# A change to a kernel

A Trainium2 kernel in Tile. Each change is traced through the code before it is run; then its result is given, and at the end why.

## The inputs

From the reference program:

~~~python
D_MODEL = 1024
BATCH = 1
SEQ = 2048
DEPTH = 1
DEC_BATCH = 8
DEC_SEQ = 1
PAST_LEN = 512
PAGE_SIZE = 128
D_MIX = D_MODEL
D_ATT = D_MIX // 2
D_CHK = D_MIX - D_ATT
HEAD_DIM = 64
N_HEADS = D_ATT // HEAD_DIM
CHUNK = 128
CH_GROUP = 128
N_GROUPS = D_CHK // CH_GROUP
Q_BLOCK = 128
EPS = 1e-6
SCALE = HEAD_DIM ** -0.5
SPLIT_IDX = (D_ATT, 2 * D_ATT, 3 * D_ATT, 3 * D_ATT + N_HEADS, 4 * D_ATT + N_HEADS,
             4 * D_ATT + N_HEADS + D_CHK, 4 * D_ATT + N_HEADS + 2 * D_CHK)
D_IN = 4 * D_ATT + N_HEADS + 3 * D_CHK
kernel_name = 'hymba_fox_chunk_gmlp_decode_step'
_drawn_inputs = setup_inputs
def setup_inputs(seed: int = 0) -> dict:
    key = jax.random.key(seed)
    ks = jax.random.split(key, 16)
    f32 = jnp.float32
    n_pages = PAST_LEN // PAGE_SIZE
    n_used = DEC_BATCH * n_pages
    n_phys = n_used + (n_used + 3) // 4
    nrm = jax.random.normal
    x_prompt = nrm(ks[0], (BATCH, SEQ, D_MODEL), f32)
    x_sample = nrm(ks[1], (DEC_BATCH, DEC_SEQ, D_MODEL), f32)
    cache_k = nrm(ks[2], (DEPTH, n_phys, PAGE_SIZE, N_HEADS, HEAD_DIM), f32)
    cache_v = nrm(ks[3], (DEPTH, n_phys, PAGE_SIZE, N_HEADS, HEAD_DIM), f32)
    cache_logf = jax.nn.log_sigmoid(3.0 + nrm(ks[4], (DEPTH, n_phys, PAGE_SIZE, N_HEADS), f32))
    page_table = jax.random.permutation(ks[5], n_phys)[:n_used].reshape(DEC_BATCH, n_pages).astype(jnp.int32)
    g_norm = 1.0 + 0.02 * nrm(ks[6], (DEPTH, D_MODEL), f32)
    w_in = nrm(ks[7], (DEPTH, D_MODEL, D_IN), f32) * D_MODEL ** -0.5
    b_f = 3.0 + 0.5 * nrm(ks[8], (DEPTH, N_HEADS), f32)
    g_q = 1.0 + 0.02 * nrm(ks[9], (DEPTH, HEAD_DIM), f32)
    g_k = 1.0 + 0.02 * nrm(ks[10], (DEPTH, HEAD_DIM), f32)
    g_v = 1.0 + 0.02 * nrm(ks[11], (DEPTH, D_CHK), f32)
    w_s = nrm(ks[12], (DEPTH, N_GROUPS, CHUNK, CHUNK), f32) * CHUNK ** -0.5
    b_s = 1.0 + 0.1 * nrm(ks[13], (DEPTH, N_GROUPS, CHUNK), f32)
    w_out = nrm(ks[14], (DEPTH, D_MIX, D_MODEL), f32) * D_MIX ** -0.5
    return {'x_prompt': x_prompt, 'x_sample': x_sample, 'cache_k': cache_k, 'cache_v': cache_v,
            'cache_logf': cache_logf, 'page_table': page_table, 'g_norm': g_norm, 'w_in': w_in,
            'b_f': b_f, 'g_q': g_q, 'g_k': g_k, 'g_v': g_v, 'w_s': w_s, 'b_s': b_s, 'w_out': w_out}
def setup_inputs(seed=0):
    import zlib
    import numpy as np
    out = dict(_drawn_inputs(seed))
    spreads = {}
    factors = {'cache_logf': 3.08, 'g_norm': 2.721, 'g_q': 25.047, 'g_v': 7.463}
    for name, (base, spread) in spreads.items():
        noise = np.random.default_rng([zlib.crc32(name.encode()), seed]).standard_normal(out[name].shape)
        drawn = base * np.exp(spread * noise) if base else spread * noise
        out[name] = __import__('jax').numpy.asarray(drawn.astype(out[name].dtype))
    for name, factor in factors.items():
        out[name] = (out[name] * factor).astype(out[name].dtype)
    return out
~~~

## The kernel

This version passes the check below. Parts that the changes do not touch are left out, as marked.

~~~python
from contextlib import ExitStack
from itertools import chain
import concourse.bass as bass
import concourse.tile as tile
from concourse import bass_utils, mybir
from concourse.masks import make_identity
from concourse._compat import with_exitstack
F32 = mybir.dt.float32
F32R = mybir.dt.float32r
BF16 = mybir.dt.bfloat16
I32 = mybir.dt.int32
AF = mybir.ActivationFunctionType
ALU = mybir.AluOpType
AX = mybir.AxisListType
PSUM = bass.MemoryType.PSUM
DRAM = bass.MemoryType.DRAM
P = 128
SEQ = 2048
D = 1024
KT = D // P
NT = SEQ // P
NH = 8
HD = 64
NG = 4
EPS = 1e-6
SCALE = HD ** -0.5
BIG = 1e30
DB = 8
NPG = 4
D_IN = 3592
OQ, OK, OV, OF = 0, 512, 1024, 1536
OZA, OU, OGV, OZC = 1544, 2056, 2568, 3080
NCP = 2
FILL = 0.50
FILL7 = 0.95
FLAG = 7000.0
WOLAG = 9000.0
WOSTEP = 1500.0
OLAG = 9000.0
GTLAG = 8000.0
STLAG = 5000.0
STLAST = 2500.0
SLAG = 3000.0
LAG = 6400.0
AVB = 8
WK = 11
FGAP = 1500.0
NSC = 2
NTP = 3
NAV = 2
UNITS = [(h, c) for h in range(6) for c in range(4)] + [(6, 0), (6, 1), (6, 2), (7, 0), (6, 3), (7, 1), (7, 2), (7, 3)]
AHEAD = 0.8
QLEAD = 6
PRE = 1.2
DEC = (3300, 15000, 26000, 14000)
DSTART = 1
DGATE = 6000.0
OAHEAD = 3
KORDER = (4, 5, 6, 7, 0, 1, 2, 3)
WOENG = ('act',)
OFIRST = 2
PAIRS = (14,)
KSTART = 8
PACE = 800.0
SSTART = 10000.0
NBET = 2
GLAG = 2500.0
RLAG = 2800.0
LAG2 = [0.0] * 14 + [1500.0, 6000.0]
TLAG = 1300.0
TLAG0 = 1300.0
ACLAG = 5000.0
@with_exitstack
def hymba_step(ctx, tc, x_prompt, x_sample, cache_k, cache_v, cache_logf, page_table, g_norm, w_in,
# ... lines 75 to 95 left out
    const = ctx.enter_context(tc.tile_pool(name="const", bufs=1))
    big = ctx.enter_context(tc.tile_pool(name="big", bufs=16))
    med = ctx.enter_context(tc.tile_pool(name="med", bufs=11))
    wk = ctx.enter_context(tc.tile_pool(name="wk", bufs=WK))
    sm = ctx.enter_context(tc.tile_pool(name="sm", bufs=12))
    dr = ctx.enter_context(tc.tile_pool(name="dr", bufs=1, space=DRAM))
    cnt = [0]
    def tname(t):
        cnt[0] += 1
        return f"{t}_{cnt[0]}"
    def s8(dt=F32, t="s8"):
        return big.tile([P, 2048], dt, tag="s8", name=tname(t))
    def s4(dt=F32, t="s4"):
        return med.tile([P, D], dt, tag="s4", name=tname(t))
    def raw2():
        return med.tile([P, 512], F32, tag="raw", bufs=3, name=tname("raw"))
    def s2(dt=F32, t="s2"):
        return wk.tile([P, 512], dt, tag="t2", name=tname(t))
    def small(n):
        return sm.tile([P, 8], F32, tag="sm", name=tname("sm"))[:, :n]
    pool_of = {}
    def bank(tag, n=512):
        pool, bufs = pool_of[tag]
        return pool.tile([P, n], F32, tag=tag, bufs=bufs, name=tname(tag))
    class Pe:
        clock = 0.0
        waiting = []
# ... lines 123 to 125 left out
    def pe(ns):
        Pe.clock += ns
    def later(ns, fn):
        Pe.given += 1
        Pe.waiting.append((Pe.clock + ns, Pe.given, fn))
        Pe.waiting.sort(key=lambda w_: w_[:2])
    def give():
        seen, last = len(nc.cur_bb.bb.instructions), Pe.last
        Pe.waiting.pop(0)[2]()
        for i in nc.cur_bb.bb.instructions[seen:] if last is not None else ():
            if i.engine != mybir.EngineType.PE:
                tc.add_manual_dep(i, last.name, mybir.DependencyInfo(mybir.DependencyClass.NoSync,
                                                                     mybir.DependencyReason.DATA), reason="given late")
    def pump(all_=False):
        while Pe.waiting and (all_ or Pe.waiting[0][0] <= Pe.clock):
            give()
        if not all_ and Pe.clock >= Pe.side:
            m = next(mgen)
            mdone[0] += m
            Pe.side = Pe.clock + PACE if mdone[0] < AHEAD * MT else 1e12
        if not all_ and Pe.clock >= Pe.decode:
            Pe.decode = Pe.clock + (next(Pe.steps, None) or 1e12)
    def mm(out, lhsT, rhs, start, stop, ns):
        Pe.last = nc.tensor.matmul(out, lhsT, rhs, start=start, stop=stop).ins
        pe(ns)
    def transpose(out, in_, idn):
        Pe.last = nc.tensor.transpose(out, in_, idn).ins
        pe(109)
    ctx.enter_context(tc.manual_schedule(engines={mybir.EngineType.PE}))
    zero1 = const.tile([P, 1], F32, name="zero1")
    nc.vector.memset(zero1, 0.0)
    nc.scalar.activation(sm.tile([P, 8], F32, tag="sm", name="junk0")[:, :1], zero1, AF.Square, bias=zero1)
    ident = const.tile([P, P], F32, name="ident")
    make_identity(nc, ident)
    identb = const.tile([P, P], BF16, name="identb")
# ... lines 161 to 165 left out
    maskb = const.tile([P, 2, P], BF16, name="maskb")
# ... lines 167 to 172 left out
    mhalf = const.tile([P, 8], F32, name="mhalf")
    nc.gpsimd.memset(mhalf, -0.5)
    pt_sb = const.tile([1, DB * NPG], I32, name="pt_sb")
    gT = const.tile([P, KT], F32, name="gT")
    nc.scalar.dma_start(gT, g_norm[0].rearrange("(k p) -> p k", p=P), allow_slow_non_contiguous=True)
    gqk = const.tile([P, 2, HD], F32, name="gqk")
    bfb = const.tile([P, NH], F32, name="bfb")
    gvT = const.tile([P, NG], F32, name="gvT")
    bsb = const.tile([P, NG, P], F32, name="bsb")
    w00 = const.tile([DB, NG], F32, name="w00")
    fz_all = const.tile([P, NT, NH], F32, name="fz_all")
    last = const.tile([NH, 4], F32, name="last")
    wst = s4(F32R, "wst").rearrange("s (g t) -> s g t", g=NG)
    hTs = const.tile([P, KT, 40], F32R, name="hTs")
    qk_hi = dr.tile([2 * 512, SEQ], F32, name="qk_hi")
    qk_lo = dr.tile([2 * 512, SEQ], F32, name="qk_lo")
    v_st = dr.tile([NH, P, NT, HD], F32, name="v_st")
    mixT = dr.tile([512, SEQ], F32, name="mixT")
    gm = dr.tile([NT, P, KT, P], F32, name="gm")
    zT = dr.tile([512, SEQ], F32, name="zT")
    aT = dr.tile([512, SEQ], F32, name="aT")
    kx = dr.tile([NH, 4, SEQ], F32, name="kx")
    rT = dr.tile([NH, SEQ], F32, name="rT")
    p_s = dr.tile([DB, D_IN], F32, name="p_s")
    q_s = dr.tile([DB, 512], F32, name="q_s")
    kept = dr.tile([P, 512], F32, name="kept")
    mrow = dr.tile([NH, 2, SEQ], F32, name="mrow")
    tiny = dr.tile([3, DB, NH], F32, name="tiny")
    def rstd_of(ss, n, rows, inv_n):
        r = small(n)[:rows]
        nc.gpsimd.tensor_scalar(r, ss, inv_n, EPS, op0=ALU.mult, op1=ALU.add)
        nc.gpsimd.tensor_tensor(r, r, mhalf[:rows, :n], op=ALU.pow)
        return r
    def split(hi, lo, src, eng):
        if eng == "act":
            nc.scalar.copy(hi, src)
        elif eng == "dve":
            nc.vector.tensor_copy(hi, src)
        else:
            nc.gpsimd.tensor_scalar(hi, src, 1.0, 0.0, op0=ALU.mult, op1=ALU.add)
        nc.vector.tensor_tensor(lo, src, hi.bitcast(F32), op=ALU.subtract)
    def split_weights(hi, lo, src, g, eng):
        if eng == "act":
            nc.scalar.activation(hi, src, AF.Copy, scale=g)
        else:
            nc.gpsimd.tensor_scalar(hi, src, g, 0.0, op0=ALU.mult, op1=ALU.add)
        nc.vector.scalar_tensor_tensor(lo, src, g, hi.bitcast(F32), op0=ALU.mult, op1=ALU.subtract)
# ... lines 220 to 257 left out
    def norm_tile(xa, xv, rows=P):
        nc.sync.dma_start(xv, xa)
        junk = wk.tile([P, D], BF16, tag="t2", name=tname("junk"))[:rows]
        ss = small(1)[:rows]
        nc.scalar.activation(junk, xv, AF.Square, bias=zero1[:rows], accum_out=ss)
        r = rstd_of(ss, 1, rows, 1.0 / D)
        nc.vector.tensor_scalar(xv, xv, r, None, op0=ALU.mult)
        return xv
    xpair = {}
    def norm_prompt(i):
        if i < NT - 4:
            if i % 2 == 0:
                xpair[i // 2] = s8(t="xp")
            xv = xpair[i // 2][:, (i % 2) * D:(i % 2 + 1) * D]
        else:
            xv = s4(t="xt")
        return norm_tile(x[i * P:(i + 1) * P], xv)
# ... lines 275 to 288 left out
    def turn_sample(hv):
        pt = bank("tp")
        for k in range(KT):
            transpose(pt[:, k * DB:(k + 1) * DB], hv[:, k * P:(k + 1) * P], ident[:DB, :DB])
        p3 = pt[:, :KT * DB].rearrange("p (k t) -> p k t", k=KT)
        nc.vector.memset(hTs.bitcast(F32), 0.0)
        split(hTs[:, :, 0:DB], hTs[:, :, 32:32 + DB], p3, "act")
    def together(*gens):
        gens = list(gens)
        while gens:
            for g in list(gens):
                if next(g, None) is None:
                    gens.remove(g)
                else:
                    pump()
    def tok_products(unit, n, i):
        t = slice((i % 4) * P, (i % 4 + 1) * P)
        po = bank("acc")
        for k in range(KT):
            wh, wl = unit[k]
            hi, lo = (a[:, k % 4, t] for a in hT[i // 4][k // 4])
            mm(po[:, :n], hi, wh, k == 0, False, n * 0.422)
            mm(po[:, :n], hi, wl, False, False, n * 0.422)
            mm(po[:, :n], lo, wh, False, k == KT - 1, n * 0.422)
            yield 1
        return po
    def sample_products(unit, n, segs):
        po = bank("acc")
# ... lines 317 to 324 left out
        c0 = 0
# ... lines 326 to 328 left out
    def norm_factors(src, n, width, rows=P):
        sq = s2(t="sq")[:rows, :n * width]
        nc.scalar.activation(sq, src, AF.Square, bias=zero1[:rows])
        ss = small(n)[:rows]
        nc.vector.tensor_reduce(ss, sq.rearrange("p (n d) -> p n d", n=n), axis=AX.X, op=ALU.add)
        return rstd_of(ss, n, rows, 1.0 / width)
    def scaled(src, r, n, width, rows=P):
        o = s2(t="nrm")[:rows]
        ov = o[:, :n * width].rearrange("p (n d) -> p n d", n=n)
        nc.vector.tensor_tensor(ov, src.rearrange("p (n d) -> p n d", n=n),
                                r.unsqueeze(2).to_broadcast([rows, n, width]), op=ALU.mult)
        return o, ov
    def mul_g(ov, a, b, gap, width, rows=P):
        nc.vector.tensor_tensor(ov[:, a:b], ov[:, a:b], gap.unsqueeze(1).to_broadcast([rows, b - a, width]),
                                op=ALU.mult)
    def qkv_tile(u, unit, i):
        po = yield from tok_products(unit, 392 if u == 3 else 384, i)
# ... lines 346 to 363 left out
                def turn():
                    pt = bank("tp")
                    for j in range(m // 2):
                        transpose(pt[:, j * P:(j + 1) * P], o[:, j * P:(j + 1) * P], ident)
                    hi, lo = s2(F32R, "qkh")[:, :cols], s2(F32R, "qkl")[:, :cols]
                    split(hi, lo, pt[:, :cols], "act")
                    for src, dst in ((hi, qk_hi), (lo, qk_lo)):
                        nc.sync.dma_start(dst[f0:f0 + cols, t0:t0 + P].rearrange("(j p) t -> p j t", p=P),
                                          src.rearrange("p (j t) -> p j t", t=P).bitcast(F32))
# ... lines 373 to 385 left out
        po = yield from tok_products(unit, 512, i)
        r = norm_factors(po, NG, P)
        hi, lo = s2(F32R, "gvh"), s2(F32R, "gvl")
        def scale():
            o, _ = scaled(po, r, NG, P)
            split(hi, lo, o, "act")
# ... lines 392 to 409 left out
    def feat_steps(po, unit, f0, cp):
        for k in range(KT):
            wh, wl = unit[k]
            a, b = wh[:, f0:f0 + P], wl[:, f0:f0 + P]
            hi, lo = (t[:, k % 4] for t in hT[cp][k // 4])
            mm(po, a, hi, k == 0, False, 216)
            mm(po, a, lo, False, False, 216)
            mm(po, b, hi, False, k == KT - 1, 216)
            yield 648
    def twice_silu(po):
        th, sz = s2(t="th"), s2(t="sz")
        nc.scalar.activation(th, po, AF.Tanh, bias=zero1, scale=0.5)
        nc.vector.scalar_tensor_tensor(sz, th, 1.0, po, op0=ALU.add, op1=ALU.mult)
        return sz
    def cols_of(t, f, cp):
        return t[f * P:(f + 1) * P, cp * 512:(cp + 1) * 512]
    def gm_of(k, c):
        return gm[4 * c:4 * c + 4, :, k].rearrange("j p t -> p j t")
    def by_tiles(t):
        return t.rearrange("p (j t) -> p j t", j=4)
    def u_steps(unit, f0, f, cp, tag, mx):
        nc.sync.dma_start(mx, cols_of(mixT, f, cp))
        po = bank(tag)
        yield from feat_steps(po, unit, f0, cp)
        nc.vector.scalar_tensor_tensor(mx, mx, 0.5, po, op0=ALU.mult, op1=ALU.mult)
    def zc_steps(unit, f0, f, cp, tag, mx):
        po = bank(tag)
        yield from feat_steps(po, unit, f0, cp)
        sz = twice_silu(po)
        nc.gpsimd.tensor_tensor(mx, mx, sz, op=ALU.mult)
        nc.sync.dma_start(gm_of(4 + f, cp), by_tiles(mx))
    def za_steps(unit, f0, f, cp, tag):
        po = bank(tag)
        yield from feat_steps(po, unit, f0, cp)
        nc.sync.dma_start(cols_of(zT, f, cp), twice_silu(po))
    def gates():
# ... lines 446 to 453 left out
        def step():
            if next(steps, 1) is None:
                later(GLAG, step)
            else:
                nc.sync.dma_start(lf_out.rearrange("(n p) h -> p n h", p=P), lf3, allow_slow_non_contiguous=True)
                later(3000, turn)
        def turn(b=0):
# ... lines 461 to 467 left out
            nc.vector.tensor_copy(last[:, b:b + 1], cs[:, 511:512])
            def parts():
                ch, cl = s2(F32R, "ch")[:NH], s2(F32R, "cl")[:NH]
                split(ch, cl, cs, "act")
                for r, t in enumerate((ch, cl)):
                    nc.sync.dma_start(kx[:, r, b * 512:(b + 1) * 512], t.bitcast(F32))
                if b < 3:
                    turn(b + 1)
            later(GLAG, parts)
        later(GLAG, step)
    B = DB
    BH = DB * NH
    am_s = dr.tile([B, D], F32, name="am_s")
    z_s = dr.tile([B, 512], F32, name="z_s")
    o_s = dr.tile([B, NPG, NH * 576], F32, name="o_s")
    def silu2(z):
        th = s2(t="th")[:B]
        nc.scalar.activation(th, z, AF.Tanh, bias=zero1[:B], scale=0.5)
        nc.vector.scalar_tensor_tensor(th, th, 1.0, z, op0=ALU.add, op1=ALU.mult)
        return th
    def from_ps(o, n=512):
        t = s2(t="ps")[:B, :n]
        nc.sync.dma_start(t, p_s[:, o:o + n])
        return t
    def decode_gate():
        gvb = s2(t="gvb")[:B]
        gvp = from_ps(OGV)
        nc.sync.dma_start(gvb, g_v[0].partition_broadcast(B))
        yield DGATE
        r = norm_factors(gvp, NG, P, rows=B)
        yield DGATE
        gvn, _ = scaled(gvp, r, NG, P, rows=B)
        nc.vector.tensor_tensor(gvn, gvn, gvb, op=ALU.mult)
        nc.sync.dma_start(gvs_out, gvn)
        u_, zc_ = from_ps(OU), from_ps(OZC)
        m2 = s2(t="m2")[:B]
        m3 = m2.rearrange("p (g c) -> p g c", g=NG)
        nc.vector.tensor_tensor(m3, gvn.rearrange("p (g c) -> p g c", g=NG),
                                w00.unsqueeze(2).to_broadcast([B, NG, P]), op=ALU.mult)
        nc.vector.tensor_tensor(m3, m3, bsb[:B, :, 0:1].to_broadcast([B, NG, P]), op=ALU.add)
        yield DGATE
        nc.vector.scalar_tensor_tensor(m2, m2, 0.5, u_, op0=ALU.mult, op1=ALU.mult)
        nc.vector.tensor_tensor(m2, m2, silu2(zc_), op=ALU.mult)
        nc.sync.dma_start(am_s[:, 512:], m2)
        za_ = from_ps(OZA)
        yield DGATE
        nc.sync.dma_start(z_s, silu2(za_))
# ... lines 515 to 544 left out
    dmas = [None, None]
    def page_loads(b, gs, jobs):
        prev = dmas.pop(0)
        for g in gs:
            at = pt_sb[0:1, b * NPG + g:b * NPG + g + 1]
            with (tc.issue_after(prev.ins) if prev is not None else ExitStack()):
                reg = nc.sync.value_load(at, min_val=0, max_val=n_phys - 1)
            for src, dst in jobs:
                ins = nc.sync.dma_start(dst(g), src[bass.ds(reg, 1)].rearrange("o p f -> (o p) f"))
        dmas.append(ins)
    def gates_and_scores(t):
        return (t[:, i * NPG * BH:(i + 1) * NPG * BH].rearrange("p (n m) -> p n m", n=NPG) for i in range(2))
    def decode_scores():
        keep = s2(t="keep")
        lfp, sc = gates_and_scores(keep)
# ... lines 560 to 571 left out
    def decode_attention():
        keep = s8(t="keep")
        nc.sync.dma_start(keep[:, :512], kept)
        lfp, sc = gates_and_scores(keep)
        prT = keep[:, 512:896].rearrange("p (n m) -> p n m", n=NPG)
        nc.vector.memset(prT[:, :, BH:], 0.0)
        own = small(8)[:BH]
        nc.sync.dma_start(own[:, 0:1], tiny[0].rearrange("b (h o) -> (b h) o", o=1))
        nc.sync.dma_start(own[:, 1:2], tiny[1].rearrange("b (h o) -> (b h) o", o=1))
        yield 8000
        one, lfT, cc = (s2(t=t)[:BH] for t in ("one", "lfT", "cc"))
        nc.vector.memset(one, 1.0)
        pt = bank("tp")
        for g in range(NPG):
            transpose(pt[:BH, g * P:(g + 1) * P], lfp[:, g], ident)
        nc.scalar.copy(lfT, pt[:BH])
        nc.vector.tensor_tensor_scan(cc, one, lfT, 0.0, op0=ALU.mult, op1=ALU.add)
        pt = bank("tp")
        for g in range(NPG):
            transpose(pt[:BH, g * P:(g + 1) * P], sc[:, g], ident)
        lg = s2(t="lg")[:BH]
        nc.vector.tensor_tensor(lg, cc, pt[:BH], op=ALU.add)
        nc.vector.tensor_tensor(own[:, 0:1], own[:, 0:1], own[:, 1:2], op=ALU.add)
        nc.vector.tensor_tensor(own[:, 0:1], own[:, 0:1], cc[:, 511:512], op=ALU.add)
        nc.vector.tensor_reduce(own[:, 2:3], lg, axis=AX.X, op=ALU.min)
        nc.vector.tensor_tensor(own[:, 2:3], own[:, 2:3], own[:, 0:1], op=ALU.min)
        yield DGATE
        nc.scalar.activation(lg, lg, AF.Exp, bias=own[:, 2:3], scale=-1.0, accum_out=own[:, 3:4])
        nc.scalar.activation(own[:, 4:5], own[:, 0:1], AF.Exp, bias=own[:, 2:3], scale=-1.0)
        yield DGATE
        nc.vector.tensor_tensor(own[:, 5:6], own[:, 3:4], own[:, 4:5], op=ALU.add)
        nc.vector.reciprocal(own[:, 6:7], own[:, 5:6])
        nc.vector.tensor_scalar(lg, lg, own[:, 6:7], None, op0=ALU.mult)
        nc.vector.tensor_tensor(own[:, 7:8], own[:, 4:5], own[:, 6:7], op=ALU.mult)
        nc.sync.dma_start(tiny[2].rearrange("b (h o) -> (b h) o", o=1), own[:, 7:8])
        yield DEC[1]
        pt = bank("tp")
        for g in range(NPG):
            transpose(pt[:, g * BH:(g + 1) * BH], lg[:, g * P:(g + 1) * P], ident[:BH, :BH])
        nc.scalar.copy(prT[:, :, :BH], pt[:, :NPG * BH].rearrange("p (n m) -> p n m", n=NPG))
        for b in range(B):
            hs = slice(b * NH, (b + 1) * NH)
            vb = s8(t="vb").rearrange("p (g f) -> p g f", g=NPG)
            page_loads(b, range(NPG), [(cv, lambda g: vb[:, g])])
            def summed(b=b, vb=vb):
                po = bank("tp")
                for g in range(NPG):
                    mm(po[g * 32:(g + 1) * 32], prT[:, g, b * NH:b * NH + 32], vb[:, g], True, True, 216)
                t = s2(t="ob")
                nc.scalar.copy(t, po)
                decoded[0] += 1
                for g in range(NPG):
                    nc.sync.dma_start(o_s[b, g, :NH * 512].rearrange("(n f) -> n f", n=NH), t[g * 32:g * 32 + NH])
            later(DEC[3], summed)
            yield DEC[2]
    def decode_out():
        am = s4(t="am")[:B]
        a2 = am[:, :512]
        nc.sync.dma_start(am[:, 512:], am_s[:, 512:])
        prs = small(NH)[:B]
        nc.sync.dma_start(prs, tiny[2])
        v_ = from_ps(OV)
        o4, ob, zb = s8(t="o4")[:B], s2(t="ob")[:B], s2(t="zb")[:B]
        nc.sync.dma_start(o4.rearrange("b (g n d) -> b g n d", g=NPG, n=NH),
                          o_s.rearrange("b g (n x) -> b g n x", n=NH)[:, :, :, :HD])
        nc.sync.dma_start(zb, z_s)
        xys = s4(t="xys")[:B]
        nc.sync.dma_start(xys, xs)
        yield
        nc.vector.tensor_tensor(a2.rearrange("p (n d) -> p n d", n=NH), v_.rearrange("p (n d) -> p n d", n=NH),
                                prs.unsqueeze(2).to_broadcast([B, NH, HD]), op=ALU.mult)
        nc.vector.tensor_reduce(ob, o4.rearrange("b (g f) -> b f g", g=NPG), axis=AX.X, op=ALU.add)
        nc.vector.tensor_tensor(a2, a2, ob, op=ALU.add)
        nc.vector.scalar_tensor_tensor(a2, a2, 0.5, zb, op0=ALU.mult, op1=ALU.mult)
        yield
        yield from out_sample(am, xys)
    def out_sample(am, xys):
        pt = bank("tp")
# ... lines 650 to 668 left out
    def fill_weights(o, pair=None):
        hi, lo = (t.rearrange("p (k f) -> p k f", k=KT) for t in pair or (s4(F32R, "fh"), s4(F32R, "fl")))
        got = []
        def halves(half, raw):
            for k in range(4):
                kk = 4 * half + k
                nc.gpsimd.tensor_scalar(raw[:, k], raw[:, k], gT[:, kk:kk + 1], 0.0, op0=ALU.mult, op1=ALU.add)
            sl = slice(4 * half, 4 * half + 4)
            nc.gpsimd.tensor_scalar(hi[:, sl], raw, 1.0, 0.0, op0=ALU.mult, op1=ALU.add)
            nc.gpsimd.tensor_tensor(lo[:, sl], raw, hi[:, sl].bitcast(F32), op=ALU.subtract)
            got.extend((hi[:, k], lo[:, k]) for k in range(4 * half, 4 * half + 4))
        for half in range(2):
# ... lines 681 to 687 left out
        nxt = first.pop()
# ... lines 689 to 701 left out
                    yield from za_steps(unit, 0, f, cp, "fl")
                elif n % 3 == 1:
                    mxs[cp] = s2(t="mxu")
                    yield from u_steps(unit, 0, f, cp, "fl", mxs[cp])
                else:
                    yield from zc_steps(unit, 0, f, cp, "fl", mxs.pop(cp))
                yield 0
        while min(len(unit) for unit in units) < KT:
# ... lines 710 to 712 left out
            yield from u_steps(units[0], 0, f, cp, "fl", mx)
            yield 0
            yield from zc_steps(units[1], 0, f, cp, "fl", mx)
# ... lines 716 to 721 left out
    def fillers():
        yield from filler()
        load_out_weights(1)
        yield from out_tiles()
    fgen = fillers()
    debt, hold = [0.0], [0.0]
    def fill(ns):
        debt[0] += ns
        while debt[0] > 0 and Pe.clock >= hold[0]:
            got = next(fgen, None)
            if got is None or got < 0:
                debt[0] = 0.0
                return
            if got == 0:
                hold[0] = Pe.clock + FGAP
            debt[0] -= got
    def load_keys(h):
        k2 = s8(F32R, "k2")
        b = 512 + h * HD
        nc.sync.dma_start(k2[:HD].bitcast(F32), qk_hi[b:b + HD])
        nc.sync.dma_start(k2[HD:HD + 4].bitcast(F32), kx[h])
        return dict(h=h, k2=k2)
    def load_values(hd):
        k1 = s8(F32R, "k1")
        h = hd["h"]
        b = 512 + h * HD
        nc.sync.dma_start(k1[:HD].bitcast(F32), qk_hi[b:b + HD])
        nc.sync.dma_start(k1[HD:].bitcast(F32), qk_lo[b:b + HD])
        vst = s4(t="vst").rearrange("p (n e) -> p n e", e=HD)
        nc.sync.dma_start(vst, v_st[h])
        hd.update(k1=k1, vst=vst)
    def pieces(nk):
        n = (nk + 511) // 512
        if nk % n == 0 and (nk // n) % 2 == 0 and nk // n >= 256:
            return [(a * (nk // n), nk // n) for a in range(n)]
        return [(a * 512, min(512, nk - a * 512)) for a in range(n)]
    def load_queries(h, c):
        while (h, c) not in shifted:
            if next(mgen, None) is None:
                give()
            pump()
        t = s4(F32R, "q2")
        a, cs = h * HD, slice(c * 512, (c + 1) * 512)
        nc.sync.dma_start(t[:HD, :512].bitcast(F32), qk_hi[a:a + HD, cs])
        nc.sync.dma_start(t[HD:, :512].bitcast(F32), qk_hi[a:a + HD, cs])
        nc.sync.dma_start(t[:HD, 512:].bitcast(F32), qk_lo[a:a + HD, cs])
        nc.sync.dma_start(t[HD:HD + 2, 512:].bitcast(F32), kx[h, 2:4, cs])
        nc.sync.dma_start(t[HD + 2:HD + 4, 512:].bitcast(F32), mrow[h, :, cs])
        return t
    def load_hi(h, c):
        t = s4(F32R, "q1")
        a, cs = h * HD, slice(c * 1024, (c + 1) * 1024)
        nc.sync.dma_start(t[:HD].bitcast(F32), qk_hi[a:a + HD, cs])
        nc.sync.dma_start(t[HD:HD + 2].bitcast(F32), kx[h, 2:4, cs])
        return t
    def maxima(hd):
        h = hd["h"]
        nxt = qhi.pop() if qhi else load_hi(h, 0)
        for c in range(2):
            q = nxt
            for i in range(8 * c, 8 * c + 8):
                if i == 2:
                    nxt = load_hi(h, 1)
                if i == 10 and h + 1 < NH:
                    qhi.append(load_hi(h + 1, 0))
                cut = pieces((i + 1) * P)
                if i % 4 == 0:
                    part = sm.tile([P, 4, len(cut)], F32, tag="mn", bufs=3, name=tname("mn"))
                for n, (c0, m) in enumerate(cut):
                    sp = bank("tp")[:, :m]
                    end = n == len(cut) - 1
                    mm(sp, q[:HD + 2, (i % 8) * P:(i % 8 + 1) * P], hd["k2"][:HD + 2, c0:c0 + m], True, not end,
                       max(m, 256) * 0.422)
                    if end:
                        mm(sp[:, m - P:], identb, maskb[:, 0], False, True, 56)
                    nc.vector.tensor_reduce(part[:, i % 4, n:n + 1], sp, axis=AX.X, op=ALU.min)
                    yield m * 0.422
                if i % 4 == 3:
                    shifts(h, i // 4, part)
    shifted = set()
    qhi = []
    def shifts(h, c, part):
        mx = sm.tile([P, 2, 4], F32R, tag="mx", bufs=2, name=tname("mx"))
        if c:
            m4 = small(4)
            nc.vector.tensor_reduce(m4, part, axis=AX.X, op=ALU.min)
        else:
            m4 = part[:, :, 0]
        nc.vector.tensor_scalar(mx[:, 0], m4, -1.0, None, op0=ALU.mult)
        nc.vector.scalar_tensor_tensor(mx[:, 1], m4, -1.0, mx[:, 0].bitcast(F32), op0=ALU.mult, op1=ALU.subtract)
        def turn():
            pt = bank("tp")
            transpose(pt[:8, :P], mx.rearrange("p r n -> p (r n)").bitcast(F32), ident)
            t = s2(t="mt")[:8, :P]
            nc.scalar.copy(t, pt[:8, :P])
            def store():
                for r in range(2):
                    nc.sync.dma_start(mrow[h, r, c * 512:(c + 1) * 512].rearrange("(n p) -> n p", p=P), t[4 * r:4 * r + 4])
                shifted.add((h, c))
            later(3500, store)
        later(SLAG, turn)
    avq = []
    def run_av(keep):
        while len(avq) > keep:
            avq.pop(0)()
    due = {}
    nt = [0]
    qload = {}
    def flush(slot, fn=None):
        if slot in due and fn in (None, due[slot]):
            due.pop(slot)()
    def values(at):
        h, c = UNITS[at]
        hd, q, acc, st = heads[h], qload.pop((h, c)), accs[at % 2], {}
        for kt in range(4 * c + 4):
            if kt == max(0, 4 * c + 4 - QLEAD) and at + 1 < len(UNITS):
                qload[UNITS[at + 1]] = load_queries(*UNITS[at + 1])
            n0 = max(0, kt - 4 * c) * P
            ns = max(512 - n0, 256) * 0.422
            sp = bank("sc")
            ks = slice(kt * P, (kt + 1) * P)
            mm(sp[:, n0:], hd["k1"][:, ks], q[:, n0:512], True, False, ns)
            if kt >= 4 * c:
                mm(sp[:, n0:n0 + P], identb, maskb[:, 1], False, False, 56)
            mm(sp[:, n0:], hd["k2"][:HD + 4, ks], q[:HD + 4, 512 + n0:], False, True, ns)
            if kt == 0:
                flush(at % 2)
            p = ring[nt[0] % len(ring)]
            nt[0] += 1
            nc.scalar.activation(p[:, n0:], sp[:, n0:], AF.Exp, bias=zero1, scale=-1.0)
            if kt == 0 or kt == 2 and c:
                p0 = p
# ... lines 854 to 862 left out
            else:
                nc.gpsimd.tensor_tensor(acc[:, n0:], acc[:, n0:], p[:, n0:], op=ALU.add)
                if kt == 4 * c + 1:
                    nc.gpsimd.tensor_tensor(acc, acc, accd, op=ALU.add)
            def step(kt=kt, p=p, n0=n0, acc=acc, c=c, st=st, at=at):
                if kt == 0:
                    st["av"] = bank("av")
                av, fin = st["av"], kt == 4 * c + 3
                e = kt % 2
                mm(av[e * HD:(e + 1) * HD, n0:], hd["vst"][:, kt], p[:, n0:], kt < 2, kt >= 4 * c + 2,
                   (512 - n0) * 0.844)
                if fin:
                    t = s2(t="at")
                    nc.scalar.copy(t[:HD], av[HD:])
                    nc.vector.tensor_tensor(t[:HD], t[:HD], av[:HD], op=ALU.add)
                    later(STLAG if h < NH - 2 else STLAST, lambda: nc.sync.dma_start(aT[h * HD:(h + 1) * HD, c * 512:(c + 1) * 512], t[:HD]))
                    def add_up():
                        pt = bank("tp")
                        for j in range(4):
                            transpose(pt[:, j * P:(j + 1) * P], acc[:, j * P:(j + 1) * P], ident)
                        rs = small(4)
                        nc.vector.tensor_reduce(rs, pt.rearrange("p (j k) -> p j k", j=4), axis=AX.X, op=ALU.add)
                        nc.vector.reciprocal(rs, rs)
                        def done():
                            pt = bank("tp")
                            transpose(pt[:4, :P], rs, ident)
                            t = s2(t="rt")[:4, :P]
                            nc.scalar.copy(t, pt[:4, :P])
                            def store():
                                nc.sync.dma_start(rT[h, c * 512:(c + 1) * 512].rearrange("(n p) -> n p", p=P), t)
                                if h % 2:
                                    later(STLAST, lambda: gate(h // 2, c))
                            later(STLAG if h < NH - 2 else STLAST, store)
                        later(2000, done)
                    due[at % 2] = add_up
                    later(ACLAG, lambda: flush(at % 2, add_up))
            avq.append(step)
            if kt % AVB == AVB - 1 or kt == 4 * c + 3:
                run_av(0)
            yield 2 * ns + (512 - n0) * 0.844
    MT = 17408 * 0.422
    VT = 17408 * 0.422 * 4
    heads = {}
    def all_maxima():
        for h in range(NH):
            yield from maxima(heads[h])
            if h + 1 < NH:
                load_values(heads[h + 1])
    wo_hl = {}
    def load_out_weights(f):
        tiles = []
        def load(n, k):
            if n % 2 == 0:
                tiles.append(s8(F32R, "wo"))
            t = tiles[-1]
            hi, lo = (t[:, (2 * (n % 2) + r) * 512:(2 * (n % 2) + r + 1) * 512] for r in range(2))
            raw = raw2()
            nc.sync.dma_start(raw, wo[k * P:(k + 1) * P, f * 512:(f + 1) * 512])
            def parts():
                split(hi, lo, raw, WOENG[n % len(WOENG)])
                wo_hl[k, f] = hi, lo
            later(WOLAG, parts)
        for n, k in enumerate(KORDER):
            later(n * WOSTEP, lambda n=n, k=k: load(n, k))
    def gate(k, c):
        a, z, r = s2(t="ga"), s2(t="gz"), s2(t="gr")
        cs = slice(c * 512, (c + 1) * 512)
        nc.sync.dma_start(z, cols_of(zT, k, c))
        nc.sync.dma_start(a, cols_of(aT, k, c))
        for o in range(2):
            nc.sync.dma_start(r[o * HD:(o + 1) * HD], rT[2 * k + o, cs].partition_broadcast(HD))
        def products():
            nc.gpsimd.tensor_tensor(z, z, r, op=ALU.mult)
            nc.vector.scalar_tensor_tensor(a, a, 0.5, z, op0=ALU.mult, op1=ALU.mult)
            later(STLAG if k < NH // 2 - 1 else STLAST, stores)
        def stores():
            nc.sync.dma_start(gm_of(k, c), by_tiles(a))
            if k == NH // 2 - 1:
                finished[0] += 1
                for i in range(OFIRST if finished[0] == 1 else 0):
                    prepare(i)
        later(GTLAG, products)
    def out_inputs(i):
        g, xy = s4(t="g"), s4(t="xy")
        nc.sync.dma_start(g, gm[i].rearrange("p k t -> p (k t)"))
        nc.sync.dma_start(xy, x[i * P:(i + 1) * P])
        got = {}
        def parts():
            am = s8(F32R, "am")
            hi, lo = (am[:, r * D:(r + 1) * D] for r in range(2))
            split(hi, lo, g, "act")
            hi, lo = (t.rearrange("p (k t) -> p k t", k=KT) for t in (hi, lo))
            got.update(hi=hi, lo=lo, xy=xy)
        later(OLAG, parts)
        return got
    def out_products(i, hi, lo, xy, tags):
        for f in range(2):
            fs = slice(f * 512, (f + 1) * 512)
            po = bank(tags[f])
            for n, k in enumerate(KORDER):
                wh, wl = wo_hl[k, f]
                mm(po, hi[:, k], wh, n == 0, False, 216)
                mm(po, hi[:, k], wl, False, False, 216)
                mm(po, lo[:, k], wh, False, n == KT - 1, 216)
                yield 648
            nc.vector.tensor_tensor(xy[:, fs], xy[:, fs], po, op=ALU.add)
            yield 0
            if i == NT - 1:
                nc.scalar.dma_start(y[i * P:(i + 1) * P, fs], xy[:, fs])
        if i < NT - 1:
            nc.scalar.dma_start(y[i * P:(i + 1) * P], xy)
    finished = [0]
    ins = {}
    def prepare(i):
        if i < NT and i not in ins and finished[0] > i // 4:
            ins[i] = out_inputs(i)
    last_phase = [False]
    def out_tiles():
        gs = None
        for i in range(NT):
            while i not in ins or not ins[i] or len(wo_hl) < 2 * KT:
                prepare(i)
                if last_phase[0]:
                    give()
                else:
                    yield -1
            for n in range(1, OAHEAD + 1):
                prepare(i + n)
            if i == 8:
                for _ in Pe.steps:
                    pass
                while decoded[0] < B:
                    give()
                gs = decode_out()
            if gs is not None and i < 12:
                next(gs, None)
            yield from out_products(i, **ins.pop(i), tags=("sc", "av") if last_phase[0] else ("fl", "fl"))
    mgen = all_maxima()
    mdone = [0.0]
    SEGS = [[(0, 384)], [(384, 384)], [(768, 384)], [(1152, 392)],
            [(OGV, 512)], [(OU, 256), (OZC, 256)], [(OU + 256, 256), (OZC + 256, 256)], [(OZA, 512)]]
    WID = [sum(m for _, m in s) for s in SEGS]
    order = [3, 0, 1, 2, 4, 5, 6, 7]
    with ExitStack() as p1:
        psa = p1.enter_context(tc.tile_pool(name="psa", bufs=2, space=PSUM, reuse_waits="tile"))
        pool_of.update(acc=(psa, 4), tp=(psa, 2), pm=(psa, 2))
        normd = {0: norm_prompt(0)}
        raws = [s8(t="wraw") for _ in range(2)]
        units = {order[0]: load_unit(SEGS[order[0]], [raws[k // 4][:, (k % 4) * 512:(k % 4 + 1) * 512]
                                                      for k in range(KT)],
                                     lambda: turn_tile(0, normd.pop(0)))}
        normd[1] = norm_prompt(1)
# ... lines 1015 to 1028 left out
        def mix_weights():
            wsp = bank("tp")
            for g in range(NG):
                transpose(wsp[:, g * P:(g + 1) * P], wsr[:, g * P:(g + 1) * P], ident)
            wsp3 = wsp.rearrange("s (g t) -> s g t", g=NG)
            split(wst[:, :, :P], wst[:, :, P:], wsp3, "act")
# ... lines 1035 to 1089 left out
    psb = ctx.enter_context(tc.tile_pool(name="psb", bufs=1, space=PSUM, reuse_waits="tile"))
    pool_of.update(sc=(psb, NSC), tp=(psb, NTP), av=(psb, NAV), fl=(psb, 1))
# ... lines 1092 to 1096 left out
    Pe.side = 1e12
    while mdone[0] < AHEAD * MT:
        c = next(mgen)
        mdone[0] += c
        fill(c * PRE)
        pump()
    qload[UNITS[0]] = load_queries(*UNITS[0])
    vdone = 0.0
    for at, (h, c) in enumerate(UNITS):
        if c == 0 and h < NH - 1:
            heads[h + 1] = load_keys(h + 1)
        if (h, c) == (DSTART, 0):
            Pe.decode, Pe.steps = Pe.clock, chain(decode_gate(), decode_attention())
        dose = FILL if at < len(UNITS) - 3 else FILL7
        for v in values(at):
            vdone += v
            fill(v * dose)
            pump()
            while mdone[0] / MT < min(vdone / VT + AHEAD, NH):
                m = next(mgen, None)
                if m is None:
                    mdone[0] = NH * MT
                    break
                mdone[0] += m
                fill(m * dose)
                pump()
    run_av(0)
    hold[0] = 0.0
    last_phase[0] = True
# ... lines 1126 to 1128 left out
    for i in list(nc.cur_bb.bb.instructions)[seen:]:
        if i.engine == mybir.EngineType.PE:
            last = i
        elif i.engine == mybir.EngineType.SP and last is not None:
            tc.add_manual_dep(i, last.name, mybir.DependencyInfo(mybir.DependencyClass.NoSync,
                                                                 mybir.DependencyReason.DATA), reason="given late")
_INS = ['x_prompt', 'x_sample', 'cache_k', 'cache_v', 'cache_logf', 'page_table', 'g_norm', 'w_in',
        'b_f', 'g_q', 'g_k', 'g_v', 'w_s', 'b_s', 'w_out']
_OUTS = [((1, 2048, 1024), 'float32'), ((8, 1, 1024), 'float32'), ((1, 1, 2048, 8, 64), 'float32'),
         ((1, 1, 2048, 8, 64), 'float32'), ((1, 1, 2048, 8), 'float32'), ((1, 8, 1, 8, 64), 'float32'),
         ((1, 8, 1, 8, 64), 'float32'), ((1, 8, 1, 8), 'float32'), ((1, 8, 1, 4, 128), 'float32')]
def kernel(**inputs):
# ... lines 1141 to 1147 left out
    for name in _INS:
        a = _np.ascontiguousarray(inputs[name])
        arrays[f"in_{name}_dram"] = a
        args.append(nc.dram_tensor(f"in_{name}_dram", a.shape, _mybir.dt.from_np(a.dtype), kind="ExternalInput").ap())
    for i, (shape, dtype) in enumerate(_OUTS):
        dt = _mybir.dt.from_np(_np.dtype(dtype))
        args.append(nc.dram_tensor(f"out_{i}_dram", shape, dt, kind="ExternalOutput").ap())
# ... lines 1155 to 1159 left out
~~~

## The check

Each version is built for the chip and then run in the instruction-level simulator with its race detector on. The run must end, and the outputs must be finite and agree with the reference within bounds. A version can fail by a data race, a semaphore race, a deadlock, NaN or inf, wrong values, a read of memory that it has not written, or a refusal by the build. The simulator fills memory that was never written with NaN and refuses most reads of bytes that still belong to an earlier tile. Tile gives a tile its slot at its first write; tiles of one tag take their slots in the order in which the code first writes them, while other ready work may be reordered; a deadlock over slots is found when the kernel is built. The race detector takes semaphore waits and drains, with what follows from them, as order. Queue order serves between TensorE's matmuls and transposes, except in the row-tile case below; on another engine it does not order a compute instruction's write after an earlier compute instruction's read, whatever the distance. It also counts as data races, when nothing orders them, two engines on one PSUM bank and 32-partition quadrant, reads included; two matmuls from different row tiles of one tiling mode into one bank and quadrant; and two Pool instructions in which different Q7 cores both read or both write the same 16 partitions, the cores being counted from each operand's start partition. A wait on an engine's compute instruction covers its earlier compute instructions. Most reads of SBUF or PSUM bytes last written under another tensor's name are refused, padding included.

## Change 1, to the kernel above

~~~diff
--- before.py
+++ after.py
@@ -37,7 +37,10 @@
 WOLAG = 9000.0
 WOSTEP = 1500.0
 OLAG = 9000.0
-GTLAG = 8000.0
+GTLAG = 4000.0
+OLAG0 = 5000.0
+RTLAG = 1500.0
+NDENSE = 4
 STLAG = 5000.0
 STLAST = 2500.0
 SLAG = 3000.0
@@ -48,11 +51,11 @@
 NSC = 2
 NTP = 3
 NAV = 2
-UNITS = [(h, c) for h in range(6) for c in range(4)] + [(6, 0), (6, 1), (6, 2), (7, 0), (6, 3), (7, 1), (7, 2), (7, 3)]
+UNITS = [(h, c) for h in range(6) for c in range(4)] + [(6, 0), (6, 1), (7, 0), (6, 2), (7, 1), (6, 3), (7, 2), (7, 3)]
 AHEAD = 0.8
-QLEAD = 6
+QLEAD = 10
 PRE = 1.2
-DEC = (3300, 15000, 26000, 14000)
+DEC = (3300, 15000, 22000, 14000)
 DSTART = 1
 DGATE = 6000.0
 OAHEAD = 3
@@ -585,7 +588,11 @@
         for g in range(NPG):
             transpose(pt[:BH, g * P:(g + 1) * P], lfp[:, g], ident)
         nc.scalar.copy(lfT, pt[:BH])
-        nc.vector.tensor_tensor_scan(cc, one, lfT, 0.0, op0=ALU.mult, op1=ALU.add)
+        for g in range(NPG):
+            gs_ = slice(g * P, (g + 1) * P)
+            nc.vector.tensor_tensor_scan(cc[:, gs_], one[:, gs_], lfT[:, gs_], cc[:, g * P - 1:g * P] if g else 0.0,
+                                         op0=ALU.mult, op1=ALU.add)
+            yield 1500
         pt = bank("tp")
         for g in range(NPG):
             transpose(pt[:BH, g * P:(g + 1) * P], sc[:, g], ident)
@@ -774,32 +781,31 @@
         nc.sync.dma_start(t[:HD].bitcast(F32), qk_hi[a:a + HD, cs])
         nc.sync.dma_start(t[HD:HD + 2].bitcast(F32), kx[h, 2:4, cs])
         return t
-    def maxima(hd):
-        h = hd["h"]
-        nxt = qhi.pop() if qhi else load_hi(h, 0)
-        for c in range(2):
-            q = nxt
-            for i in range(8 * c, 8 * c + 8):
-                if i == 2:
-                    nxt = load_hi(h, 1)
-                if i == 10 and h + 1 < NH:
-                    qhi.append(load_hi(h + 1, 0))
-                cut = pieces((i + 1) * P)
-                if i % 4 == 0:
-                    part = sm.tile([P, 4, len(cut)], F32, tag="mn", bufs=3, name=tname("mn"))
-                for n, (c0, m) in enumerate(cut):
-                    sp = bank("tp")[:, :m]
-                    end = n == len(cut) - 1
-                    mm(sp, q[:HD + 2, (i % 8) * P:(i % 8 + 1) * P], hd["k2"][:HD + 2, c0:c0 + m], True, not end,
-                       max(m, 256) * 0.422)
-                    if end:
-                        mm(sp[:, m - P:], identb, maskb[:, 0], False, True, 56)
-                    nc.vector.tensor_reduce(part[:, i % 4, n:n + 1], sp, axis=AX.X, op=ALU.min)
-                    yield m * 0.422
-                if i % 4 == 3:
-                    shifts(h, i // 4, part)
+    HALVES = list(dict.fromkeys((h, c // 2) for h, c in UNITS))
+    def maxima(h, c, ahead):
+        hd, at = heads[h], HALVES.index((h, c // 2))
+        for half in HALVES[:1] if at == 0 else ():
+            if half not in qhi:
+                qhi[half] = load_hi(*half)
+        q = qhi[h, c // 2]
+        for i in range(4 * c, 4 * c + 4):
+            if i % 4 == 2 and at + 1 < len(HALVES) and HALVES[at + 1] not in qhi:
+                qhi[HALVES[at + 1]] = load_hi(*HALVES[at + 1])
+            cut = pieces((i + 1) * P)
+            if i % 4 == 0:
+                part = sm.tile([P, 4, len(cut)], F32, tag="mn", bufs=3, name=tname("mn"))
+            for n, (c0, m) in enumerate(cut):
+                sp = bank("tp")[:, :m]
+                end = n == len(cut) - 1
+                mm(sp, q[:HD + 2, (i % 8) * P:(i % 8 + 1) * P], hd["k2"][:HD + 2, c0:c0 + m], True, not end,
+                   max(m, 256) * 0.422)
+                if end:
+                    mm(sp[:, m - P:], identb, maskb[:, 0], False, True, 56)
+                nc.vector.tensor_reduce(part[:, i % 4, n:n + 1], sp, axis=AX.X, op=ALU.min)
+                yield m * 0.422
+        shifts(h, c, part)
     shifted = set()
-    qhi = []
+    qhi = {}
     def shifts(h, c, part):
         mx = sm.tile([P, 2, 4], F32R, tag="mx", bufs=2, name=tname("mx"))
         if c:
@@ -834,7 +840,8 @@
         h, c = UNITS[at]
         hd, q, acc, st = heads[h], qload.pop((h, c)), accs[at % 2], {}
         for kt in range(4 * c + 4):
-            if kt == max(0, 4 * c + 4 - QLEAD) and at + 1 < len(UNITS):
+            if at + 1 < len(UNITS) and UNITS[at + 1] not in qload and kt >= 4 * c + 4 - (
+                    QLEAD if UNITS[at + 1] in shifted else 4):
                 qload[UNITS[at + 1]] = load_queries(*UNITS[at + 1])
             n0 = max(0, kt - 4 * c) * P
             ns = max(512 - n0, 256) * 0.422
@@ -872,10 +879,15 @@
                 mm(av[e * HD:(e + 1) * HD, n0:], hd["vst"][:, kt], p[:, n0:], kt < 2, kt >= 4 * c + 2,
                    (512 - n0) * 0.844)
                 if fin:
-                    t = s2(t="at")
-                    nc.scalar.copy(t[:HD], av[HD:])
-                    nc.vector.tensor_tensor(t[:HD], t[:HD], av[:HD], op=ALU.add)
-                    later(STLAG if h < NH - 2 else STLAST, lambda: nc.sync.dma_start(aT[h * HD:(h + 1) * HD, c * 512:(c + 1) * 512], t[:HD]))
+                    if h % 2 == 0:
+                        t = s2(t="at")
+                        nc.scalar.copy(t[:HD], av[HD:])
+                        nc.vector.tensor_tensor(t[:HD], t[:HD], av[:HD], op=ALU.add)
+                        later(STLAG, lambda: nc.sync.dma_start(aT[h * HD:(h + 1) * HD, c * 512:(c + 1) * 512], t[:HD]))
+                    else:
+                        t = s2(t="ga")
+                        nc.scalar.copy(t[HD:], av[:HD])
+                        nc.vector.tensor_tensor(t[HD:], t[HD:], av[HD:], op=ALU.add)
                     def add_up():
                         pt = bank("tp")
                         for j in range(4):
@@ -886,13 +898,14 @@
                         def done():
                             pt = bank("tp")
                             transpose(pt[:4, :P], rs, ident)
-                            t = s2(t="rt")[:4, :P]
-                            nc.scalar.copy(t, pt[:4, :P])
+                            r = s2(t="rt")[:4, :P]
+                            nc.scalar.copy(r, pt[:4, :P])
+                            ins_ = gate_inputs(h // 2, c, t) if h % 2 else None
                             def store():
-                                nc.sync.dma_start(rT[h, c * 512:(c + 1) * 512].rearrange("(n p) -> n p", p=P), t)
+                                nc.sync.dma_start(rT[h, c * 512:(c + 1) * 512].rearrange("(n p) -> n p", p=P), r)
                                 if h % 2:
-                                    later(STLAST, lambda: gate(h // 2, c))
-                            later(STLAG if h < NH - 2 else STLAST, store)
+                                    later(STLAST, lambda: gate(h // 2, c, *ins_))
+                            later(STLAG if h < NH - 2 else RTLAG, store)
                         later(2000, done)
                     due[at % 2] = add_up
                     later(ACLAG, lambda: flush(at % 2, add_up))
@@ -904,10 +917,11 @@
     VT = 17408 * 0.422 * 4
     heads = {}
     def all_maxima():
-        for h in range(NH):
-            yield from maxima(heads[h])
-            if h + 1 < NH:
-                load_values(heads[h + 1])
+        for n, (h, c) in enumerate(UNITS):
+            ahead = UNITS[n + 1][0] if n + 1 < len(UNITS) else 0
+            yield from maxima(h, c, ahead)
+            if "k1" not in heads[ahead] and ahead < NH - 1:
+                load_values(heads[ahead])
     wo_hl = {}
     def load_out_weights(f):
         tiles = []
@@ -924,13 +938,15 @@
             later(WOLAG, parts)
         for n, k in enumerate(KORDER):
             later(n * WOSTEP, lambda n=n, k=k: load(n, k))
-    def gate(k, c):
-        a, z, r = s2(t="ga"), s2(t="gz"), s2(t="gr")
+    def gate_inputs(k, c, a):
+        z, r = s2(t="gz"), s2(t="gr")
         cs = slice(c * 512, (c + 1) * 512)
         nc.sync.dma_start(z, cols_of(zT, k, c))
-        nc.sync.dma_start(a, cols_of(aT, k, c))
-        for o in range(2):
-            nc.sync.dma_start(r[o * HD:(o + 1) * HD], rT[2 * k + o, cs].partition_broadcast(HD))
+        nc.sync.dma_start(a[:HD], aT[2 * k * HD:(2 * k + 1) * HD, cs])
+        nc.sync.dma_start(r[:HD], rT[2 * k, cs].partition_broadcast(HD))
+        return a, z, r
+    def gate(k, c, a, z, r):
+        nc.sync.dma_start(r[HD:], rT[2 * k + 1, c * 512:(c + 1) * 512].partition_broadcast(HD))
         def products():
             nc.gpsimd.tensor_tensor(z, z, r, op=ALU.mult)
             nc.vector.scalar_tensor_tensor(a, a, 0.5, z, op0=ALU.mult, op1=ALU.mult)
@@ -953,23 +969,22 @@
             split(hi, lo, g, "act")
             hi, lo = (t.rearrange("p (k t) -> p k t", k=KT) for t in (hi, lo))
             got.update(hi=hi, lo=lo, xy=xy)
-        later(OLAG, parts)
+        later(OLAG if i >= OFIRST else OLAG0, parts)
         return got
-    def out_products(i, hi, lo, xy, tags):
-        for f in range(2):
-            fs = slice(f * 512, (f + 1) * 512)
-            po = bank(tags[f])
-            for n, k in enumerate(KORDER):
-                wh, wl = wo_hl[k, f]
-                mm(po, hi[:, k], wh, n == 0, False, 216)
-                mm(po, hi[:, k], wl, False, False, 216)
-                mm(po, lo[:, k], wh, False, n == KT - 1, 216)
-                yield 648
-            nc.vector.tensor_tensor(xy[:, fs], xy[:, fs], po, op=ALU.add)
-            yield 0
-            if i == NT - 1:
-                nc.scalar.dma_start(y[i * P:(i + 1) * P, fs], xy[:, fs])
-        if i < NT - 1:
+    def out_products(i, f, hi, lo, xy, tag):
+        fs = slice(f * 512, (f + 1) * 512)
+        po = bank(tag)
+        for n, k in enumerate(KORDER):
+            wh, wl = wo_hl[k, f]
+            mm(po, hi[:, k], wh, n == 0, False, 216)
+            mm(po, hi[:, k], wl, False, False, 216)
+            mm(po, lo[:, k], wh, False, n == KT - 1, 216)
+            yield 648
+        nc.vector.tensor_tensor(xy[:, fs], xy[:, fs], po, op=ALU.add)
+        yield 0
+        if i == NT - 1:
+            nc.scalar.dma_start(y[i * P:(i + 1) * P, fs], xy[:, fs])
+        elif f == 1:
             nc.scalar.dma_start(y[i * P:(i + 1) * P], xy)
     finished = [0]
     ins = {}
@@ -979,24 +994,25 @@
     last_phase = [False]
     def out_tiles():
         gs = None
-        for i in range(NT):
-            while i not in ins or not ins[i] or len(wo_hl) < 2 * KT:
+        halves = [(0, 0), (1, 0), (0, 1), (1, 1)] + [(i, f) for i in range(2, NT) for f in range(2)]
+        for n, (i, f) in enumerate(halves):
+            while i not in ins or not ins[i] or (KORDER[-1], f) not in wo_hl:
                 prepare(i)
                 if last_phase[0]:
                     give()
                 else:
                     yield -1
-            for n in range(1, OAHEAD + 1):
-                prepare(i + n)
-            if i == 8:
+            for j in range(2 if n < 4 else i + 1, n + 1 if n < 4 else i + OAHEAD + 1):
+                prepare(j)
+            if (i, f) == (8, 0):
                 for _ in Pe.steps:
                     pass
                 while decoded[0] < B:
                     give()
                 gs = decode_out()
-            if gs is not None and i < 12:
+            if gs is not None and i < 12 and f == 0:
                 next(gs, None)
-            yield from out_products(i, **ins.pop(i), tags=("sc", "av") if last_phase[0] else ("fl", "fl"))
+            yield from out_products(i, f, **ins[i], tag=("sc", "av")[f] if last_phase[0] else "fl")
     mgen = all_maxima()
     mdone = [0.0]
     SEGS = [[(0, 384)], [(384, 384)], [(768, 384)], [(1152, 392)],
@@ -1103,11 +1119,13 @@
     qload[UNITS[0]] = load_queries(*UNITS[0])
     vdone = 0.0
     for at, (h, c) in enumerate(UNITS):
-        if c == 0 and h < NH - 1:
-            heads[h + 1] = load_keys(h + 1)
+        if c == 0 and h < NH - 2 or (h, c) == (NH - 3, 2):
+            heads[len(heads)] = load_keys(len(heads))
+        if (h, c) == (NH - 2, 1):
+            load_values(heads[NH - 1])
         if (h, c) == (DSTART, 0):
             Pe.decode, Pe.steps = Pe.clock, chain(decode_gate(), decode_attention())
-        dose = FILL if at < len(UNITS) - 3 else FILL7
+        dose = FILL if at < len(UNITS) - NDENSE else FILL7
         for v in values(at):
             vdone += v
             fill(v * dose)
~~~

### Trace

1. Diff in order.
 - Constants: GTLAG 4000; new OLAG0, RTLAG, NDENSE; `UNITS` moves (7,0), (6,2), (7,1), (6,3); QLEAD 10; DEC[2] 22000.
 - `decode_attention`: one scan becomes four over `cc`, `one`, `lfT` (tag t2), with yields.
 - `maxima(h, c, ahead)`: runs per unit; `qhi` becomes a dict of q1 tiles (tag s4).
 - `values`: new rule for loading q2; odd heads write t[HD:] of a "ga" tile instead of `aT`.
 - `done`, `gate_inputs`, `gate`: z, the low half of a and the low half of r are loaded in `done`; the high half of r in `gate`.
 - `all_maxima` follows `UNITS`; `load_values` is guarded by `"k1" not in`.
 - `out_products` handles one f; `out_tiles` walks `halves`; `ins` is no longer popped.
 - Main loop: new places for `load_keys` and `load_values`.

2. Scan. Does the chain keep its values? g=0 starts from 0.0; g=1 starts from `cc[:, 127:128]`, g=3 from `cc[:, 383:384]`. Each is a [32,1] fp32 SBUF operand written by the preceding scan. The Trainium skill's Vector page warns that a DVE drain does not protect such a scalar; here the tracked tile access makes a read-after-write dependency, so a wait is generated. All operands start at partition 0, one quadrant. The first `pt` is consumed by `nc.scalar.copy(lfT, pt[:BH])` before any yield, so no tp bank stays open over the yields. Closed.

3. Does every half have its query tile? HALVES is (0,0),(0,1),...,(5,1),(6,0),(7,0),(6,1),(7,1).
 - First: at=0 loads (0,0); at i=2, (0,1) is loaded.
 - Middle: c=2 of head 0 uses (0,1) and at i=10 loads (1,0).
 - End: (6,0) at i=2 loads (7,0); unit (7,0) at i=2 loads (6,1); unit (6,2) at i=10 loads (7,1), before unit (7,2).
 Each key exists before its use. Row ranges `q[:HD + 2]` are those that `load_hi` writes.

4. Are `heads[n]` present when maxima reaches them? (0,0) creates heads[1] and so on up to (5,0), which creates heads[6]; (5,2) satisfies `(NH - 3, 2)` and creates heads[7], with `len(heads)` 7 if head 0 alone existed before. Maxima first touch head 7 after units (6,0) and (6,1), at 6+(1280+3328)/17408 = 6.265 heads. Values per head cost 29808 against VT 29385, ratio 1.014. At the start of (5,2), vdone/VT is 5.07+0.077+0.195 = 5.34, so maxima stand near 6.14. That is below 6.265, and `load_queries` for (5,2) is already in `shifted`, so it does not push the generator further. Closed.

5. k1 and vst. After (0,3) `ahead` is 1, and heads[1] gets k1; after (5,3), heads[6]. Head 7 is excluded by `ahead < NH - 1` and is loaded at (6,1) in the main loop, before `values` of (7,0). The last `ahead` is 0, guarded. Head 0's own load is in omitted lines; if it is not done by the end of maxima(0,0), this loop makes it. Whether `v_st` is complete then is in omitted lines and cannot be settled here.

6. Query loading in `values`. The condition fires at kt >= 4c-6 when shifted, else at kt >= 4c. kt=4c always occurs, so every successor is loaded; `not in qload` stops duplicates. For c=0 it loads at kt=0. At the end, `at + 1 < len(UNITS)` guards the index.

7. Odd heads. `nc.scalar.copy(t[HD:], av[:HD])` reads PSUM partitions 0-63 and writes 64-127, then the Vector add takes t[HD:] and av[HD:], both starting at 64, one PSUM input. Even kt accumulate in the low half and odd kt in the high half; the sum is unchanged. Mixed row halves: rows 64-127 of a are the odd head's features, and `gate_inputs` fills rows 0-63 from aT of head 2k. Layout agrees with `cols_of(zT, k, c)`. Both Python names survive: `t` belongs to `step`, and `done` now uses `r` for its own tile, so t is not shadowed.

8. Are aT, rT and zT written, in traced order, before `gate_inputs` reads them? The closest pair is (6,0) and (7,0). After (6,0) finishes, aT is stored at +5000, rT[6] at about 5000+2000+1500 = 8500. (7,0) finishes after (6,1) and itself, 5724+2268 = 7992 at least, and its `done` comes 7000 later, near 15000. Pair (6,3)/(7,3) has 9180+12636 between. `waiting` is popped by due time, which keeps that order under `give()`. rT[2k+1] is stored in `store`, then read in `gate` through the later event. zT: filler za for feature block k comes first of each triple group; 6 chains for two column blocks are roughly 1.7 heads of dose per k, so k=3 is stored around head 5.7, against its need in unit (7,2). The printed part leaves a margin, the rest of `filler` is not printed.

9. Slots of t2 (11). A ga tile now lives about 23 µs of PE clock, gz and gr about 16. At the scans, `accs` and `accd` (allocated in omitted lines) apart: ga, gz, gr, cc, two mxu, that is six whose last accesses are traced later, plus one and lfT briefly and perhaps a second ga: up to nine. Others (th, sz, mt, rt) release soon; mt and rt are held 1.5 to 5 µs. Tight, yet no count above 11 follows from printed lines.

10. Slots of s4 (11) and s8 (16). At the end three q1 are open, (7,0), (6,1), (7,1), one more than before; with two q2 and two vst that is seven, plus up to four filler weights if still open: eleven. s8 carries k2 of 5, 6, 7 and k1 of 5, 6 during (5,2), one more than before; vb tiles finish earlier by DEC[2]. hT and ring allocation are in omitted lines, so totals cannot be formed. A deadlock over slots remains possible, not shown.

11. `out_tiles`. halves: (0,0),(1,0),(0,1),(1,1),(2,0).... Prepares: n=0,1 none; n=2 tile 2; n=3 tiles 2,3; n=4 tiles 3,4,5. Never more than four am and four xy open, as formerly with OAHEAD 3. `i not in ins` prevents reloading, since entries stay. `(KORDER[-1], f) in wo_hl` holds only after the final part of that f, and parts come in order of due time, so all eight exist. xy halves: f=0 is added before f=1 and the full store occurs at f=1; tile 15 stores each half. `next(gs)` runs at i=8..11 with f=0, four times as needed. Each accumulation group has its own bank and starts with start at n=0.

12. Weighing. No data-flow fault was found. The riskiest new access is the early read of aT and rT in `gate_inputs`, closed by `later(STLAG if h < NH - 2 else RTLAG, store)` landing well before the odd head's `done`. The residual threat is a slot cycle in t2, s4 or s8 with hidden holders, which the build would report as a deadlock. A pass is the forecast.

Verdict before the run: it passes the check (chance of passing: 72 in 100).

### Result

The version passed the check. It also gave the right result on a Trainium2 chip.

## Why change 1 passed

A near version deadlocked:

~~~text
DeadlockException: Deadlock detected!
Tile raw_2202_11678 (needed by I-11679, InstDMACopy from kernel.py::934) is waiting for a slot of tag 'raw' of pool 'med' (bufs=3); all of that tag's slots are held by raw_2192_11637, raw_2195_11653, raw_2197_11656.
Tile wo_2191_11636 (needed by I-11785, InstTensorCopy from kernel.py::211) is waiting for a slot of tag 's8' of pool 'big' (bufs=16); all of that tag's slots are held by am_2182_11608, am_2183_11611, am_2213_11730, am_2214_11733, k1_1888_10347, k1_2046_11025, k2_1868_10257, k2_1926_10503, p_1027_6154, p_1028_6155, wo_2084_11201, wo_2090_11225, wo_2105_11271, wo_2117_11317, wo_2164_11541, wo_2179_11602.
[cut]
~~~

From that version to this one:

~~~diff
--- before.py
+++ after.py
@@ -1003,6 +1003,6 @@
                 else:
                     yield -1
-            for j in range(1, OAHEAD + 1):
-                prepare(i + j)
+            for j in range(2 if n < 4 else i + 1, n + 1 if n < 4 else i + OAHEAD + 1):
+                prepare(j)
             if (i, f) == (8, 0):
                 for _ in Pe.steps:
~~~

The easiest place to break is the s8 tag (16 slots) while the first output tiles wait for the second half of the output weights. The order `(0, 0), (1, 0), (0, 1), (1, 1)` keeps the `am` tiles of 0 and 1 alive until the f=1 products, which need every f=1 `wo` tile.

The near version's `range(1, OAHEAD + 1)` called `prepare` for tiles 2 and 3 already at n=0, before the first f=0 products. Its message lists 16 holders: four `am`, six `wo`, two `k1`, two `k2`, two `p`. `wo_2191_11636` finds no slot. Its split would likely read one of the three held `raw` tiles, so `raw_2202_11678` waits as well. The first two `am` cannot end before that weight exists, and the products that wait for it likely hold up, in TensorE's order as written (`manual_schedule`), what would free the rest.

Now `range(2 if n < 4 else i + 1, n + 1 if n < 4 else i + OAHEAD + 1)` is empty for n=0 and n=1. Tile 2 comes at n=2, after `(KORDER[-1], f) not in wo_hl` with f=1 has turned false, so all f=1 splits are already written in code order. The rule, first writes of a tag taking slots in code order, comes from the statement of the check; the two waits and their holders come from the message, and the links between them are read from the code.

The trace in hindsight. The forecast was right. Step 11 decided it: it found "n=0,1 none" and that all eight `wo_hl` entries exist, but never tied these to s8, and step 10 left a slot deadlock "possible, not shown". The real risk was thus only partly closed.

False: step 2, "a [32,1] fp32 SBUF operand": `BH = DB * NH` is 64, so it is [64,1]; the argument about the wait is unchanged. Step 4, "29808": 24 × 864.256 + 3 × 2268.672 + 2376.704 = 29925, so the ratio is 1.0184, 5.34 is 5.37 and 6.14 is 6.17, still below 6.265. Step 8, "5724+2268 = 7992": 5725.7 + 2376.7 = 8102.4; "9180+12636": 9183 + 12640. Step 9, "gz and gr about 16": their last use in `products` is 5000 + 2500 + 4000 = 11500 ns after `done`, 8000 for head 7.

Steps 5, 8, 9 and 10 rested on left-out lines or estimates; the pass settles those slot and load-order doubts for this build.

To carry over. When a change interleaves output tiles so that early ones stay live until later weights arrive, count the holders of the shared tag at that wait, and check that no prefetch on the tag is first written before the last weight tile.
